# A change to a kernel

A Trainium2 kernel in Tile. Each change is traced through the code before it is run; then its result is given, and at the end why.

## The inputs

From the reference program:

~~~python
D_MODEL = 1024
BATCH = 1
SEQ = 256
DEPTH = 2
N_A_LAYERS = DEPTH // 2
N_B_LAYERS = DEPTH - N_A_LAYERS
HEAD_DIM = 64
SB_HEADS = D_MODEL // HEAD_DIM
SWA_Q_HEADS = D_MODEL // HEAD_DIM
SWA_KV_HEADS = 4
SWA_GROUP = SWA_Q_HEADS // SWA_KV_HEADS
WINDOW = 128
Q_BLOCK = 128
D_FF = 2816
ROPE_THETA = 10000.0
RMS_EPS = 1e-6
FFN_RES_SCALE = 0.5
kernel_name = "yoco_stickbreak_swa_sink_macaron"
_drawn_inputs = setup_inputs
def setup_inputs(seed: int = 0) -> dict:
    key = jax.random.key(seed)
    ks = jax.random.split(key, 20)
    f32 = jnp.float32
    def w(k, shape, fan_in):
        return jax.random.normal(k, shape, f32) * (fan_in ** -0.5)
    def gain(k, shape):
        return 1.0 + 0.02 * jax.random.normal(k, shape, f32)
    return {
        "x": jax.random.normal(ks[0], (BATCH, SEQ, D_MODEL), f32),
        "ffn1_norm": gain(ks[1], (DEPTH, D_MODEL)),
        "ffn1_w_in": w(ks[2], (DEPTH, D_MODEL, 2 * D_FF), D_MODEL),
        "ffn1_w_out": w(ks[3], (DEPTH, D_FF, D_MODEL), D_FF),
        "mix_norm": gain(ks[4], (DEPTH, D_MODEL)),
        "ffn2_norm": gain(ks[5], (DEPTH, D_MODEL)),
        "ffn2_w_in": w(ks[6], (DEPTH, D_MODEL, 2 * D_FF), D_MODEL),
        "ffn2_w_out": w(ks[7], (DEPTH, D_FF, D_MODEL), D_FF),
        "sb_w_qkv": w(ks[8], (N_A_LAYERS, D_MODEL, 3 * SB_HEADS * HEAD_DIM), D_MODEL),
        "sb_w_o": w(ks[9], (N_A_LAYERS, SB_HEADS * HEAD_DIM, D_MODEL), SB_HEADS * HEAD_DIM),
        "kv_norm": gain(ks[10], (D_MODEL,)),
        "kv_w": w(ks[11], (D_MODEL, 2 * SWA_KV_HEADS * HEAD_DIM), D_MODEL),
        "swa_w_q": w(ks[12], (N_B_LAYERS, D_MODEL, SWA_Q_HEADS * HEAD_DIM), D_MODEL),
        "swa_sinks": 0.5 * jax.random.normal(ks[13], (N_B_LAYERS, SWA_Q_HEADS), f32),
        "swa_w_o": w(ks[14], (N_B_LAYERS, SWA_Q_HEADS * HEAD_DIM, D_MODEL), SWA_Q_HEADS * HEAD_DIM),
        "final_norm": gain(ks[15], (D_MODEL,)),
    }
def setup_inputs(seed=0):
    import zlib
    import numpy as np
    out = dict(_drawn_inputs(seed))
    spreads = {}
    factors = {'ffn1_norm': 4.679,
     'mix_norm': 4.036,
     'ffn2_norm': 5.643,
     'kv_norm': 8.0,
     'swa_sinks': 31.089,
     'final_norm': 8.177}
    for name, (base, spread) in spreads.items():
        noise = np.random.default_rng([zlib.crc32(name.encode()), seed]).standard_normal(out[name].shape)
        drawn = base * np.exp(spread * noise) if base else spread * noise
        out[name] = __import__('jax').numpy.asarray(drawn.astype(out[name].dtype))
    for name, factor in factors.items():
        out[name] = (out[name] * factor).astype(out[name].dtype)
    return out
~~~

## The kernel

This version passes the check below. Lines that stand in the diff are not repeated here, as marked.

~~~python
from contextlib import ExitStack
import concourse.bass as bass
import concourse.tile as tile
from concourse import bass_utils, mybir
from concourse.masks import make_identity
from concourse._compat import with_exitstack
F32 = mybir.dt.float32
F32R = mybir.dt.float32r
BF16 = mybir.dt.bfloat16
AF = mybir.ActivationFunctionType
ALU = mybir.AluOpType
AX = mybir.AxisListType
P = 128
D = 1024
KD = D // P
NT = 2
S = NT * P
DFF = 2816
KF = DFF // P
HD = 64
H = 16
# ... lines 22 to 28 stand in the diff
    tc: tile.TileContext,
    x, ffn1_norm, ffn1_w_in, ffn1_w_out, mix_norm, ffn2_norm, ffn2_w_in, ffn2_w_out,
    sb_w_qkv, sb_w_o, kv_norm, kv_w, swa_w_q, swa_sinks, swa_w_o, final_norm,
    rope, out,
):
    nc = tc.nc
    PE, ACT, DVE, POOL = nc.tensor, nc.scalar, nc.vector, nc.gpsimd
    def sb(name, bufs, **kw):
        return ctx.enter_context(tc.tile_pool(name=name, bufs=bufs, **kw))
    const = sb("const", 1)
    hpool = sb("hpool", 1)
    npool = sb("npool", 2)
    xtp = sb("xtp", 1)
    rawp = sb("rawp", 3)
    pairp = sb("pairp", 5)
    kvp = sb("kvp", 1)
    psum = sb("psum", 3, space=bass.MemoryType.PSUM)
    def big(name):
# ... lines 47 to 52 stand in the diff
        hi = pairp.tile([P, a, b], F32R, name="w_hi", tag="hi")
        lo = pairp.tile([P, a, b], F32R, name="w_lo", tag="lo")
        st = a // pieces
        for i in range(0, a, st):
            sl = slice(i, i + st)
# ... lines 58 to 72 stand in the diff
    POOL.tensor_copy(out=identb, in_=ident)
    mhalf = const.tile([P, 1], F32, name="mhalf")
    POOL.memset(mhalf, -0.5)
    def triangle(name, base, sign, value, dt):
        f = const.tile([P, P], F32, name=name + "_f", tag="tri_f", bufs=2)
        POOL.memset(f, 0.0)
        POOL.affine_select(out=f, in_=f, compare_op=ALU.is_ge, fill=value, base=base,
                           pattern=[[-sign, P]], channel_multiplier=sign)
        m = const.tile([P, P], dt, name=name)
        POOL.tensor_copy(out=m, in_=f)
        return m
    mask_sb = triangle("mask_sb", -1, -1, NEG, BF16)
    mask_own = triangle("mask_own", 0, 1, NEG, BF16)
    mask_prev = triangle("mask_prev", -1, -1, NEG, BF16)
    ntri = triangle("ntri", -1, -1, -1.0, F32R)
    onesf = const.tile([P, P], F32, name="onesf", tag="tri_f", bufs=2)
# ... lines 89 to 98 stand in the diff
            sl = slice(j * 512, (j + 1) * 512)
            junk = npool.tile([P, 512], BF16, name="junk", tag="junk", bufs=1)
            ACT.activation(out=junk, in_=h[t][:, sl], func=AF.Square, scale=1.0 / 32.0,
                           accum_out=ssq[:, j:j + 1])
        base = npool.tile([P, 1], F32, name="base", tag="base", bufs=4)
        DVE.scalar_tensor_tensor(out=base, in0=ssq[:, 0:1], scalar=EPS, in1=ssq[:, 1:2],
                                 op0=ALU.add, op1=ALU.add)
        rstd = npool.tile([P, 1], F32, name="rstd", tag="rstd", bufs=4)
        POOL.tensor_tensor(out=rstd, in0=base, in1=mhalf, op=ALU.pow)
        return rstd
    def scaled(t, rstd, g):
        xn = npool.tile([P, D], F32, name="xn", tag="xn")
        for j in range(2):
            sl = slice(j * 512, (j + 1) * 512)
            DVE.scalar_tensor_tensor(out=xn[:, sl], in0=h[t][:, sl], scalar=rstd, in1=g[:, sl],
                                     op0=ALU.mult, op1=ALU.mult)
        return xn
# ... lines 116 to 147 stand in the diff
            ts_ = slice(t * P, (t + 1) * P)
# ... lines 149 to 289 stand in the diff
        DVE.tensor_mul(out=tmp[:, :, 0:32], in0=src[:, :, 32:64], in1=sin[:, :, 0:32])
        DVE.tensor_mul(out=tmp[:, :, 32:64], in0=src[:, :, 0:32], in1=sin[:, :, 32:64])
        DVE.tensor_mul(out=dst, in0=src, in1=cos)
# ... lines 293 to 432 stand in the diff
def _rope():
    import numpy as np
    half = HD // 2
    inv = (10000.0 ** (-np.arange(half, dtype=np.float64) / half)).astype(np.float32)
    ang = (np.arange(S, dtype=np.float32)[:, None] * inv[None, :]).astype(np.float64)
    cos = np.concatenate([np.cos(ang)] * 2, axis=1)
    sin = np.concatenate([-np.sin(ang), np.sin(ang)], axis=1)
    return np.ascontiguousarray(np.stack([cos, sin, cos / 8, sin / 8], axis=1).astype(np.float32))
def kernel(**inputs):
    import numpy as _np
    import concourse.bacc as _bacc
    import concourse.tile as _tile
    from concourse import mybir as _mybir
    from concourse.bass_utils import run_bass_kernel_spmd as _run
    nc = _bacc.Bacc("TRN2", target_bir_lowering=False, num_devices=1)
    arrays, args = {}, []
    given = [(name, inputs[name]) for name in _INS] + [("rope", _rope())]
    for name, a in given:
        a = _np.ascontiguousarray(a)
        arrays[f"in_{name}_dram"] = a
        args.append(nc.dram_tensor(f"in_{name}_dram", a.shape, _mybir.dt.from_np(a.dtype), kind="ExternalInput").ap())
    for i, (shape, dtype) in enumerate(_OUTS):
        dt = _mybir.dt.from_np(_np.dtype(dtype))
        args.append(nc.dram_tensor(f"out_{i}_dram", shape, dt, kind="ExternalOutput").ap())
    with _tile.TileContext(nc) as tc:
        kernel_body(tc, *args)
    r = _run(nc, [arrays], core_ids=[0])
    return r.results[0]["out_0_dram"]
~~~

## The check

Each version is built for the chip and then run in the instruction-level simulator with its race detector on. The run must end, and the outputs must be finite and agree with the reference within bounds. A version can fail by a data race, a semaphore race, a deadlock, NaN or inf, wrong values, a read of memory that it has not written, or a refusal by the build. The simulator fills memory that was never written with NaN and refuses most reads of bytes that still belong to an earlier tile. Tile gives a tile its slot at its first write; tiles of one tag take their slots in the order in which the code first writes them, while other ready work may be reordered; a deadlock over slots is found when the kernel is built.

## Change 1, to the kernel above

~~~diff
--- before.py
+++ after.py
@@ -22,7 +22,9 @@
 KVH = 4
 EPS = 1e-6
 NEG = -1.0e30
-TAIL = 6
+AHEAD = 3000
+ORDER_FFN = [(t, [k]) for k in range(KF - 6) for t in range(NT)] + [(t, list(range(KF - 6, KF))) for t in range(NT)]
+ORDER_O = [(0, [0, 1, 2, 3, 4, 5]), (1, [0, 1]), (0, [6, 7]), (1, [2, 3, 4, 5, 6, 7])]
 @with_exitstack
 def kernel_body(
     ctx: ExitStack,
@@ -47,6 +49,41 @@
         return psum.tile([P, 2, 512], F32, name=name, tag="big", bufs=3)
     def tp(name):
         return psum.tile([P, 512], F32, name=name, tag="tp", bufs=2)
+    class Weave:
+        def __init__(self):
+            self.time, self.chains, self.inside = 0.0, [], False
+        def spend(self, ns):
+            self.time += ns
+            if not self.inside:
+                for c in list(self.chains):
+                    while c in self.chains and c[0] <= self.time:
+                        self.step(c)
+        def step(self, c):
+            was, self.inside = self.inside, True
+            try:
+                with tc.high_priority(offset=AHEAD):
+                    c[0] = self.time + next(c[1])
+            except StopIteration:
+                self.chains.remove(c)
+            self.inside = was
+        def start(self, gen):
+            c = [self.time, gen]
+            self.chains.append(c)
+            self.step(c)
+            return c
+        def wait(self, *cs):
+            while any(c in self.chains for c in cs):
+                c = min(self.chains, key=lambda c: c[0])
+                self.time = max(self.time, c[0])
+                self.step(c)
+        def until(self, *cs):
+            while any(c in self.chains for c in cs):
+                yield 200
+    weave = Weave()
+    def mm(ps, lhsT, rhs, start, stop, passes=1):
+        PE.matmul(ps, lhsT=lhsT, rhs=rhs, start=start, stop=stop, skip_group_check=True)
+    def cols(n, passes=1):
+        weave.spend(passes * max(n, 256) / 2.4)
     def weights(src, a, b, pieces=2):
         raw = rawp.tile([P, a, b], F32, name="raw", tag="raw")
         nc.sync.dma_start(out=raw, in_=src)
@@ -58,15 +95,14 @@
             ACT.copy(out=hi[:, sl], in_=raw[:, sl])
             DVE.tensor_sub(out=lo[:, sl], in0=raw[:, sl], in1=hi[:, sl].bitcast(F32))
         return hi, lo
-    h = []
-    for t in range(NT):
-        ht = hpool.tile([P, D], F32, name=f"h{t}")
-        nc.scalar.dma_start(out=ht, in_=x[0, t * P:(t + 1) * P, :])
-        h.append(ht)
     def gain(vec):
         g = npool.tile([P, D], F32, name="gain", tag="gain")
         nc.scalar.dma_start(out=g, in_=vec.unsqueeze(0).to_broadcast([P, D]))
         return g
+    h = [hpool.tile([P, D], F32, name=f"h{t}") for t in range(NT)]
+    nc.sync.dma_start(out=h[0], in_=x[0, 0:P, :])
+    g_first = npool.tile([P, D], F32, name="gain", tag="gain")
+    nc.sync.dma_start(out=g_first, in_=ffn1_norm[0].unsqueeze(0).to_broadcast([P, D]))
     ident = const.tile([P, P], F32, name="ident")
     make_identity(nc, ident)
     identb = const.tile([P, P], BF16, name="identb")
@@ -89,10 +125,6 @@
     POOL.memset(onesf, -1.0)
     nones = const.tile([P, P], F32R, name="nones")
     POOL.tensor_copy(out=nones, in_=onesf)
-    sinks = const.tile([P, H], F32, name="sinks")
-    nc.scalar.dma_start(out=sinks, in_=swa_sinks[0].unsqueeze(0).to_broadcast([P, H]))
-    rp = const.tile([P, NT, 4, HD], F32, name="rp")
-    nc.scalar.dma_start(out=rp, in_=rope.rearrange("(t p) c d -> p t c d", p=P))
     def rstd_of(t):
         ssq = npool.tile([P, 2], F32, name="ssq", tag="ssq", bufs=4)
         for j in range(2):
@@ -116,32 +148,53 @@
     def split_to(hi, lo, src):
         ACT.copy(out=hi, in_=src)
         DVE.tensor_sub(out=lo, in0=src, in1=hi.bitcast(F32))
+    def transposes(ps, srcs):
+        for i, src in enumerate(srcs):
+            PE.transpose(out=ps[:, i * P:(i + 1) * P], in_=src, identity=ident)
+            cols(P)
+    def quarters(ps):
+        return ps.rearrange("p (a b) -> p a b", a=4)
     def transposed(t, xn, xh, xl):
         ts_ = slice(t * P, (t + 1) * P)
         for j in range(2):
             ps = tp("xT_ps")
-            for i in range(4):
-                k = 4 * j + i
-                PE.transpose(out=ps[:, i * P:(i + 1) * P], in_=xn[:, k * P:(k + 1) * P], identity=ident)
-            split_to(xh[:, 4 * j:4 * j + 4, ts_], xl[:, 4 * j:4 * j + 4, ts_],
-                     ps.rearrange("p (a b) -> p a b", a=4))
+            transposes(ps, [xn[:, k * P:(k + 1) * P] for k in range(4 * j, 4 * j + 4)])
+            split_to(xh[:, 4 * j:4 * j + 4, ts_], xl[:, 4 * j:4 * j + 4, ts_], quarters(ps))
     def mm3(ps, lh, ll, rh, rl, first, last):
-        PE.matmul(ps, lhsT=lh, rhs=rh, start=first, stop=False, skip_group_check=True)
-        PE.matmul(ps, lhsT=lh, rhs=rl, start=False, stop=False, skip_group_check=True)
-        PE.matmul(ps, lhsT=ll, rhs=rh, start=False, stop=last, skip_group_check=True)
+        mm(ps, lh, rh, first, False)
+        mm(ps, lh, rl, False, False)
+        mm(ps, ll, rh, False, last)
+        cols(ps.shape[-1], 3)
     def new_xT(pool, name):
-        return (pool.tile([P, KD, S], F32R, name=name + "_h"),
-                pool.tile([P, KD, S], F32R, name=name + "_l"))
-    def out_proj(ah, al, nk, w, scale, after):
+        return (pool.tile([P, KD, S], F32R, name=name + "_h", bufs=1),
+                pool.tile([P, KD, S], F32R, name=name + "_l", bufs=1))
+    def by_k(w):
+        return w.rearrange("(k p) n -> p k n", p=P)
+    def weights512(wv, c):
+        return [weights(wv[:, 4 * i:4 * i + 4, c:c + 512], 4, 512) for i in range(2)]
+    def dense512(ps, t, xT_, w):
+        xh, xl = xT_
+        ts_ = slice(t * P, (t + 1) * P)
+        for k in range(KD):
+            wh, wl = w[k // 4]
+            mm3(ps, xh[:, k, ts_], xl[:, k, ts_], wh[:, k % 4], wl[:, k % 4], k == 0, k == KD - 1)
+    def dense_T(ps, pairs, fs, xT_):
+        xh, xl = xT_
+        for j, (wh, wl) in enumerate(pairs):
+            for k in range(KD):
+                mm3(ps[:, j * S:(j + 1) * S], wh[:, k, fs], wl[:, k, fs], xh[:, k], xl[:, k],
+                    j == 0 and k == 0, k == KD - 1)
+    def out_proj(ah, al, nk, w, scale, after, order, ready=None):
         acc = [None, None]
         wt = {}
-        wv = w.rearrange("(k p) n -> p k n", p=P)
-        def load(k):
+        wv = by_k(w)
+        def mms(t, k):
             if k not in wt:
                 hi, lo = weights(wv[:, k:k + 2, :], 2, D)
                 for i in range(2):
                     wt[k + i] = (hi[:, i], lo[:, i])
-        def mms(t, k):
+            if ready:
+                weave.wait(*ready(k))
             if acc[t] is None:
                 acc[t] = big(f"acc{t}")
             wh, wl = wt[k]
@@ -149,141 +202,153 @@
             for j in range(2):
                 ns = slice(j * 512, (j + 1) * 512)
                 mm3(acc[t][:, j], ah[:, k, ts_], al[:, k, ts_], wh[:, ns], wl[:, ns], k == 0, k == nk - 1)
-        tail = nk - TAIL
-        for k in range(tail):
-            load(k)
-            for t in range(NT):
-                mms(t, k)
-        for k in range(tail, nk):
-            load(k)
-        for t in range(NT):
-            for k in range(tail, nk):
-                mms(t, k)
+        def finish(t):
             for j in range(2):
                 sl = slice(j * 512, (j + 1) * 512)
                 DVE.scalar_tensor_tensor(out=h[t][:, sl], in0=acc[t][:, j], scalar=scale, in1=h[t][:, sl],
                                          op0=ALU.mult, op1=ALU.add)
-            after(t)
-    def ffn(pool, xT, w_in, w_out, after):
-        xh, xl = xT
+            yield from after(t)
+        chains = []
+        for t, ks in order:
+            for k in ks:
+                mms(t, k)
+            if ks[-1] == nk - 1:
+                chains.append(weave.start(finish(t)))
+        return chains
+    def ffn(pool, xT_, made, w_in, w_out, after):
         hh = pool.tile([P, KF, S], F32R, name="hT_h")
         hl = pool.tile([P, KF, S], F32R, name="hT_l")
-        wv = w_in.rearrange("(k p) n -> p k n", p=P)
-        gw = [weights(wv[:, 4 * i:4 * i + 4, 0:512], 4, 512) for i in range(2)]
-        uw = [weights(wv[:, 4 * i:4 * i + 4, DFF:DFF + 512], 4, 512) for i in range(2)]
-        for t in range(NT):
+        wv = by_k(w_in)
+        gw = weights512(wv, 0)
+        uw = weights512(wv, DFF)
+        def act(t, ps):
             ts_ = slice(t * P, (t + 1) * P)
-            ps = big("gu")
-            for j, w in enumerate((gw, uw)):
-                for k in range(KD):
-                    wh, wl = w[k // 4]
-                    mm3(ps[:, j], xh[:, k, ts_], xl[:, k, ts_], wh[:, k % 4], wl[:, k % 4], k == 0, k == KD - 1)
             sg = pool.tile([P, 512], F32, name="sg0", tag="sg0", bufs=1)
             ACT.activation(out=sg, in_=ps[:, 0], func=AF.Silu)
             DVE.tensor_mul(out=sg, in0=sg, in1=ps[:, 1])
+            yield 2200
             tps = tp("hT_ps")
-            for i in range(4):
-                PE.transpose(out=tps[:, i * P:(i + 1) * P], in_=sg[:, i * P:(i + 1) * P], identity=ident)
-            split_to(hh[:, 0:4, ts_], hl[:, 0:4, ts_], tps.rearrange("p (a b) -> p a b", a=4))
-        for c in range(512, DFF, 256):
-            gh, gl = weights(wv[:, :, c:c + 256], KD, 256)
-            uh, ul = weights(wv[:, :, DFF + c:DFF + c + 256], KD, 256)
+            transposes(tps, [sg[:, i * P:(i + 1) * P] for i in range(4)])
+            split_to(hh[:, 0:4, ts_], hl[:, 0:4, ts_], quarters(tps))
+        for t in range(NT):
+            weave.wait(made[t])
+            ps = big("gu")
+            dense512(ps[:, 0], t, xT_, gw)
+            dense512(ps[:, 1], t, xT_, uw)
+            c = weave.start(act(t, ps))
+        for i in range(512, DFF, 256):
+            pairs = (weights(wv[:, :, i:i + 256], KD, 256), weights(wv[:, :, DFF + i:DFF + i + 256], KD, 256))
             for b in range(2):
-                f = c // P + b
-                fs = slice(b * P, (b + 1) * P)
+                f = i // P + b
                 ps = tp("gu_ps")
-                for j, (wh, wl) in enumerate(((gh, gl), (uh, ul))):
-                    o = ps[:, j * S:(j + 1) * S]
-                    for k in range(KD):
-                        mm3(o, wh[:, k, fs], wl[:, k, fs], xh[:, k], xl[:, k], j == 0 and k == 0, k == KD - 1)
+                dense_T(ps, pairs, slice(b * P, (b + 1) * P), xT_)
                 sg = pool.tile([P, S], F32, name="sg", tag="sg", bufs=2)
                 ACT.activation(out=sg, in_=ps[:, 0:S], func=AF.Silu)
                 DVE.tensor_mul(out=sg, in0=sg, in1=ps[:, S:2 * S])
                 split_to(hh[:, f], hl[:, f], sg)
-        out_proj(hh, hl, KF, w_out, 0.5, after)
+        weave.wait(c)
+        return out_proj(hh, hl, KF, w_out, 0.5, after, ORDER_FFN)
     xT = new_xT(xtp, "xT")
     def norm_into(g, xT_):
         def after(t):
-            transposed(t, scaled(t, rstd_of(t), g), *xT_)
+            xn = scaled(t, rstd_of(t), g)
+            yield 4500
+            transposed(t, xn, *xT_)
+            yield 1600
         return after
     def av(ops, par, w, v):
         rs = slice(par * HD, (par + 1) * HD)
         for i in range(2):
             vs = v(i)
-            PE.matmul(ops[rs, i * S:(i + 1) * S], lhsT=vs[0], rhs=w[:, i * S:(i + 1) * S],
-                      start=(i == 0), stop=False, skip_group_check=True)
-            PE.matmul(ops[rs, i * S + P:(i + 1) * S], lhsT=vs[1],
-                      rhs=w[:, 512 + i * P:512 + (i + 1) * P], start=False, stop=(i == 1),
-                      skip_group_check=True)
-    def stick_breaking(pool, oh, ol):
-        xh, xl = xT
-        wv = sb_w_qkv[0].rearrange("(k p) n -> p k n", p=P)
-        vw = [[weights(wv[:, 4 * i:4 * i + 4, 2 * D + 512 * j:2 * D + 512 * (j + 1)], 4, 512) for i in range(2)]
-              for j in range(2)]
-        v = []
-        for t in range(NT):
-            ts_ = slice(t * P, (t + 1) * P)
-            ps = big("v_ps")
-            for j in range(2):
-                for k in range(KD):
-                    wh, wl = vw[j][k // 4]
-                    mm3(ps[:, j], xh[:, k, ts_], xl[:, k, ts_], wh[:, k % 4], wl[:, k % 4], k == 0, k == KD - 1)
-            vt = pool.tile([P, D], F32, name=f"v{t}", bufs=1)
-            ACT.copy(out=vt[:, 0:512], in_=ps[:, 0])
-            DVE.tensor_copy(out=vt[:, 512:D], in_=ps[:, 1])
-            v.append(vt)
+            mm(ops[rs, i * S:(i + 1) * S], vs[0], w[:, i * S:(i + 1) * S], i == 0, False)
+            mm(ops[rs, i * S + P:(i + 1) * S], vs[1], w[:, 512 + i * P:512 + (i + 1) * P], False, i == 1)
+            cols(384, 4)
+    def two(ap):
+        return ap.rearrange("p (i q) -> p i q", i=2)
+    def twice(m):
+        return m.unsqueeze(1).to_broadcast([P, 2, P])
+    def stick_breaking(pool, oh, ol, made):
+        wv = by_k(sb_w_qkv[0])
+        v = [pool.tile([P, D], F32, name=f"v{t}", bufs=1) for t in range(NT)]
+        table = []
+        def values(j):
+            w = weights512(wv, 2 * D + 512 * j)
+            for t in range(NT):
+                weave.wait(made[t])
+                ps = tp("v_ps")
+                dense512(ps, t, xT, w)
+                ACT.copy(out=v[t][:, 512 * j:512 * (j + 1)], in_=ps)
+            have.append(j)
+        ops = [None] * 4
+        have = []
+        def heads(g, par, qT, kT):
+            n = 2 * g + par
+            yield 700
+            if n >= 2:
+                yield from weave.until(chains[n - 2])
+            rs = slice(par * HD, (par + 1) * HD)
+            z = big("z")
+            for i in range(2):
+                mm(z[:, 0, i * S:(i + 1) * S], kT[rs, i, 0:P], qT[rs, i, :], i == 0, False)
+            for i in range(2):
+                mm(z[:, 1, i * P:(i + 1) * P], kT[rs, i, P:S], qT[rs, i, P:S], i == 0, False)
+            mm(two(z[:, 0])[:, :, 0:P], identb, twice(mask_sb), False, False)
+            mm(two(z[:, 1, 0:S]), identb, twice(mask_sb), False, True)
+            cols(768, 4)
+            cols(512)
+            zf = z.rearrange("p a b -> p (a b)")[:, 0:768]
+            e = pool.tile([P, 768], F32, name="e")
+            if not table:
+                table.append(tc.keep_in_program_order(ACT.preload_act_table_set("natural_log_exp_and_others")))
+            ACT.activation(out=e, in_=zf, func=AF.Abs)
+            with tc.issue_after(table[0].ins):
+                ACT.activation(out=e, in_=e, func=AF.Exp, scale=-1.0)
+            ACT.activation(out=e, in_=e, func=AF.Ln, bias=1.0)
+            DVE.scalar_tensor_tensor(out=e, in0=zf, scalar=0.0, in1=e, op0=ALU.max, op1=ALU.add)
+            sh = pool.tile([P, 768], F32R, name="sp_h")
+            sl = pool.tile([P, 768], F32R, name="sp_l")
+            DVE.tensor_copy(out=sh, in_=e)
+            DVE.tensor_sub(out=sl, in0=e, in1=sh.bitcast(F32))
+            yield 6000
+            for s_ in (sh, sl):
+                mm(z[:, 0], ntri, s_[:, 0:512], False, False)
+                mm(two(z[:, 0])[:, :, P:S], nones, two(s_[:, 512:768]), False, s_ is sl)
+                mm(z[:, 1, 0:S], ntri, s_[:, 512:768], False, s_ is sl)
+                cols(1024)
+            ACT.activation(out=e, in_=zf, func=AF.Exp)
+            yield 1500
+            while len(have) <= g // 2:
+                yield 200
+            if par == 0:
+                ops[g] = tp("o_ps")
+            else:
+                yield from weave.until(chains[n - 1])
+            av(ops[g], par, e, lambda i: [v[t][:, (4 * g + 2 * i + par) * HD:(4 * g + 2 * i + par + 1) * HD]
+                                          for t in range(NT)])
+            if par == 1:
+                split_to(oh[:, 2 * g:2 * g + 2], ol[:, 2 * g:2 * g + 2], two(ops[g]))
+                yield 1500
+        chains = []
+        values(0)
         for g in range(4):
-            qh, ql = weights(wv[:, :, 256 * g:256 * (g + 1)], KD, 256)
-            kh, kl = weights(wv[:, :, D + 256 * g:D + 256 * (g + 1)], KD, 256)
+            if g == 3:
+                values(1)
+            pairs = (weights(wv[:, :, 256 * g:256 * (g + 1)], KD, 256),
+                     weights(wv[:, :, D + 256 * g:D + 256 * (g + 1)], KD, 256))
             qT = pool.tile([P, 2, S], F32, name="qT")
             kT = pool.tile([P, 2, S], F32, name="kT")
             for b in range(2):
-                fs = slice(b * P, (b + 1) * P)
                 ps = tp("qk_ps")
-                for j, (wh, wl) in enumerate(((qh, ql), (kh, kl))):
-                    o = ps[:, j * S:(j + 1) * S]
-                    for k in range(KD):
-                        mm3(o, wh[:, k, fs], wl[:, k, fs], xh[:, k], xl[:, k], j == 0 and k == 0, k == KD - 1)
+                dense_T(ps, pairs, slice(b * P, (b + 1) * P), xT)
                 ACT.mul(out=qT[:, b], in_=ps[:, 0:S], mul=0.125)
                 DVE.tensor_copy(out=kT[:, b], in_=ps[:, S:2 * S])
-            ops = tp("o_ps")
             for par in range(2):
-                rs = slice(par * HD, (par + 1) * HD)
-                z = big("z")
-                for i in range(2):
-                    PE.matmul(z[:, 0, i * S:(i + 1) * S], lhsT=kT[rs, i, 0:P], rhs=qT[rs, i, :],
-                              start=(i == 0), stop=False, skip_group_check=True)
-                for i in range(2):
-                    PE.matmul(z[:, 1, i * P:(i + 1) * P], lhsT=kT[rs, i, P:S], rhs=qT[rs, i, P:S],
-                              start=(i == 0), stop=False, skip_group_check=True)
-                mb = mask_sb.unsqueeze(1).to_broadcast([P, 2, P])
-                z0 = z[:, 0].rearrange("p (i q) -> p i q", i=2)
-                z1 = z[:, 1, 0:S].rearrange("p (i q) -> p i q", i=2)
-                PE.matmul(z0[:, :, 0:P], lhsT=identb, rhs=mb, start=False, stop=False, skip_group_check=True)
-                PE.matmul(z1, lhsT=identb, rhs=mb, start=False, stop=True, skip_group_check=True)
-                zf = z.rearrange("p a b -> p (a b)")[:, 0:768]
-                e = pool.tile([P, 768], F32, name="e")
-                ACT.activation(out=e, in_=zf, func=AF.Abs)
-                ACT.activation(out=e, in_=e, func=AF.Exp, scale=-1.0)
-                ACT.activation(out=e, in_=e, func=AF.Ln, bias=1.0)
-                DVE.scalar_tensor_tensor(out=e, in0=zf, scalar=0.0, in1=e, op0=ALU.max, op1=ALU.add)
-                sh = pool.tile([P, 768], F32R, name="sp_h")
-                sl = pool.tile([P, 768], F32R, name="sp_l")
-                DVE.tensor_copy(out=sh, in_=e)
-                DVE.tensor_sub(out=sl, in0=e, in1=sh.bitcast(F32))
-                for s_ in (sh, sl):
-                    last = s_ is sl
-                    PE.matmul(z[:, 0], lhsT=ntri, rhs=s_[:, 0:512], start=False, stop=False, skip_group_check=True)
-                    PE.matmul(z0[:, :, P:S], lhsT=nones, rhs=s_[:, 512:768].rearrange("p (i q) -> p i q", i=2),
-                              start=False, stop=last, skip_group_check=True)
-                    PE.matmul(z[:, 1, 0:S], lhsT=ntri, rhs=s_[:, 512:768], start=False, stop=last,
-                              skip_group_check=True)
-                ACT.activation(out=e, in_=zf, func=AF.Exp)
-                def vof(i):
-                    hd = 4 * g + 2 * i + par
-                    return [v[t][:, hd * HD:(hd + 1) * HD] for t in range(NT)]
-                av(ops, par, e, vof)
-            split_to(oh[:, 2 * g:2 * g + 2], ol[:, 2 * g:2 * g + 2], ops.rearrange("p (a b) -> p a b", a=2))
+                chains.append(None)
+                chains[-1] = weave.start(heads(g, par, qT, kT))
+        return chains
+    def delayed(ns, gen):
+        yield ns
+        yield from gen
     def rotary(dst, tmp, src, t, table, nh):
         cos = rp[:, t, table].unsqueeze(1).to_broadcast([P, nh, HD])
         sin = rp[:, t, table + 1].unsqueeze(1).to_broadcast([P, nh, HD])
@@ -293,140 +358,171 @@
         DVE.tensor_add(out=dst, in0=dst, in1=tmp)
     kT_s = kvp.tile([P, KVH, S], F32, name="kT_s")
     v_s = kvp.tile([P, NT, KVH * HD], F32, name="v_s")
-    def shared_kv(pool, xkv):
-        xh, xl = xkv
-        wv = kv_w.rearrange("(k p) n -> p k n", p=P)
-        w = [weights(wv[:, 4 * i:4 * i + 4, :], 4, 512) for i in range(2)]
-        for t in range(NT):
-            ts_ = slice(t * P, (t + 1) * P)
-            ps = tp("kv_ps")
-            for k in range(KD):
-                wh, wl = w[k // 4]
-                mm3(ps, xh[:, k, ts_], xl[:, k, ts_], wh[:, k % 4], wl[:, k % 4], k == 0, k == KD - 1)
+    def shared_kv(pool, xkv, made):
+        w = weights512(by_k(kv_w), 0)
+        def keys(t, ps):
             ACT.copy(out=v_s[:, t], in_=ps[:, 256:512])
             kr = pool.tile([P, KVH, 2, HD], F32, name="kr")
             tmp = pool.tile([P, KVH, HD], F32, name="kr_t")
             rotary(kr[:, :, 0, :], tmp, ps[:, 0:256].rearrange("p (n d) -> p n d", n=KVH), t, 0, KVH)
             DVE.tensor_copy(out=kr[:, :, 1, :], in_=kr[:, :, 0, :])
+            yield 2500
             tps = tp("kT_ps")
-            for g in range(KVH):
-                PE.transpose(out=tps[:, g * P:(g + 1) * P], in_=kr[:, g].rearrange("p a d -> p (a d)"),
-                             identity=ident)
-            ACT.copy(out=kT_s[:, :, ts_], in_=tps.rearrange("p (a b) -> p a b", a=KVH))
-    def sliding_window(pool, oh, ol):
-        xh, xl = xT
-        wv = swa_w_q[0].rearrange("(k p) n -> p k n", p=P)
-        qw = [[weights(wv[:, 4 * i:4 * i + 4, 512 * j:512 * (j + 1)], 4, 512) for i in range(2)] for j in range(2)]
+            transposes(tps, [kr[:, g].rearrange("p a d -> p (a d)") for g in range(KVH)])
+            ACT.copy(out=kT_s[:, :, t * P:(t + 1) * P], in_=quarters(tps))
+        chains = []
+        for t in range(NT):
+            weave.wait(made[t])
+            ps = tp("kv_ps")
+            dense512(ps, t, xkv, w)
+            chains.append(weave.start(keys(t, ps)))
+        return chains
+    def sliding_window(pool, oh, ol, made):
+        wv = by_k(swa_w_q[0])
+        qw = [weights512(wv, 512 * j) for j in range(2)]
         qT = pool.tile([P, KD, S], F32, name="qT_s", bufs=1)
+        own, prev = twice(mask_own), twice(mask_prev)
+        def queries(j, t, ps):
+            qr = pool.tile([P, 8, HD], F32, name="qr")
+            tmp = pool.tile([P, 8, HD], F32, name="qr_t")
+            rotary(qr, tmp, ps.rearrange("p (n d) -> p n d", n=8), t, 2, 8)
+            yield 3000
+            tps = tp("qT_ps")
+            transposes(tps, [qr[:, 2 * i:2 * i + 2].rearrange("p a d -> p (a d)") for i in range(4)])
+            ACT.copy(out=qT[:, 4 * j:4 * j + 4, t * P:(t + 1) * P], in_=quarters(tps))
+            yield 800
+        ops = [None] * 4
+        pts = {}
+        def heads(g, par, qs):
+            n = 2 * g + par
+            yield from weave.until(*qs)
+            while n >= 2 and n - 2 not in pts:
+                yield 200
+            rs = slice(par * HD, (par + 1) * HD)
+            z = big("zs")
+            for i in range(2):
+                mm(z[:, 0, i * S:(i + 1) * S], qT[rs, 2 * g + i, P:S], kT_s[rs, g, :], i == 0, False)
+            for i in range(2):
+                mm(z[:, 1, i * P:(i + 1) * P], qT[rs, 2 * g + i, 0:P], kT_s[rs, g, 0:P], i == 0, False)
+            z0, z1 = two(z[:, 0]), two(z[:, 1, 0:S])
+            mm(z0[:, :, 0:P], identb, prev, False, False)
+            mm(z0[:, :, P:S], identb, own, False, True)
+            mm(z1, identb, own, False, True)
+            cols(768, 4)
+            cols(768)
+            sk = sinks[:, 4 * g + par:4 * g + par + 3:2].unsqueeze(1).to_broadcast([P, 2, 2])
+            m = pool.tile([P, 2, 2], F32, name="m")
+            DVE.tensor_reduce(out=m[:, 0], in_=z0, op=ALU.max, axis=AX.X)
+            DVE.tensor_reduce(out=m[:, 1], in_=z1, op=ALU.max, axis=AX.X)
+            DVE.tensor_tensor(out=m, in0=m, in1=sk, op=ALU.max)
+            nm = pool.tile([P, 2, 2], F32, name="nm")
+            DVE.tensor_scalar(out=nm, in0=m, scalar1=-1.0, scalar2=None, op0=ALU.mult)
+            es = pool.tile([P, 2, 2], F32, name="es")
+            DVE.tensor_sub(out=es, in0=sk, in1=m)
+            sm = pool.tile([P, 2, 2], F32, name="sm")
+            e = pool.tile([P, 768], F32, name="es_p")
+            views = [(0, i, z0[:, i], e[:, i * S:(i + 1) * S]) for i in range(2)]
+            views += [(1, i, z1[:, i], e[:, 512 + i * P:512 + (i + 1) * P]) for i in range(2)]
+            for a, i, src, dst in views:
+                ACT.activation(out=dst, in_=src, func=AF.Exp, bias=nm[:, a, i:i + 1],
+                               accum_out=sm[:, a, i:i + 1])
+            ACT.activation(out=es, in_=es, func=AF.Exp)
+            DVE.tensor_add(out=sm, in0=sm, in1=es)
+            DVE.reciprocal(out=sm, in_=sm)
+            for a, i, src, dst in views:
+                DVE.tensor_scalar(out=dst, in0=dst, scalar1=sm[:, a, i:i + 1], scalar2=None, op0=ALU.mult)
+            yield 5500
+            pt = big("pt")
+            for i in range(2):
+                q0 = slice(512 + i * P, 512 + (i + 1) * P)
+                k0, k1 = slice(i * S, i * S + P), slice(i * S + P, (i + 1) * S)
+                PE.transpose(out=pt[:, 0, k0], in_=e[:, q0], identity=ident)
+                PE.transpose(out=pt[:, 0, k1], in_=e[:, k0], identity=ident)
+                PE.transpose(out=pt[:, 1, i * P:(i + 1) * P], in_=e[:, k1], identity=ident)
+                cols(768)
+            w = pool.tile([P, 768], F32, name="ws")
+            ACT.copy(out=w[:, 0:512], in_=pt[:, 0])
+            DVE.tensor_copy(out=w[:, 512:768], in_=pt[:, 1, 0:S])
+            pts[n] = True
+            yield 1300
+            if par == 0:
+                ops[g] = tp("os_ps")
+            else:
+                yield from weave.until(chains[n - 1])
+            av(ops[g], par, w, lambda i: [v_s[:, t, g * HD:(g + 1) * HD] for t in range(NT)])
+            if par == 1:
+                split_to(oh[:, 2 * g:2 * g + 2], ol[:, 2 * g:2 * g + 2], two(ops[g]))
+                yield 1500
+        qs = {}
+        chains = []
         for j in range(2):
             for t in range(NT):
-                ts_ = slice(t * P, (t + 1) * P)
+                weave.wait(made[t])
                 ps = tp("q_ps")
-                for k in range(KD):
-                    wh, wl = qw[j][k // 4]
-                    mm3(ps, xh[:, k, ts_], xl[:, k, ts_], wh[:, k % 4], wl[:, k % 4], k == 0, k == KD - 1)
-                qr = pool.tile([P, 8, HD], F32, name="qr")
-                tmp = pool.tile([P, 8, HD], F32, name="qr_t")
-                rotary(qr, tmp, ps.rearrange("p (n d) -> p n d", n=8), t, 2, 8)
-                tps = tp("qT_ps")
-                for i in range(4):
-                    PE.transpose(out=tps[:, i * P:(i + 1) * P],
-                                 in_=qr[:, 2 * i:2 * i + 2].rearrange("p a d -> p (a d)"), identity=ident)
-                ACT.copy(out=qT[:, 4 * j:4 * j + 4, ts_], in_=tps.rearrange("p (a b) -> p a b", a=4))
-            for g in (2 * j, 2 * j + 1):
-                ops = tp("os_ps")
-                for par in range(2):
-                    rs = slice(par * HD, (par + 1) * HD)
-                    z = big("zs")
-                    for i in range(2):
-                        PE.matmul(z[:, 0, i * S:(i + 1) * S], lhsT=qT[rs, 2 * g + i, P:S], rhs=kT_s[rs, g, :],
-                                  start=(i == 0), stop=False, skip_group_check=True)
-                    for i in range(2):
-                        PE.matmul(z[:, 1, i * P:(i + 1) * P], lhsT=qT[rs, 2 * g + i, 0:P], rhs=kT_s[rs, g, 0:P],
-                                  start=(i == 0), stop=False, skip_group_check=True)
-                    z0 = z[:, 0].rearrange("p (i s) -> p i s", i=2)
-                    z1 = z[:, 1, 0:S].rearrange("p (i s) -> p i s", i=2)
-                    own = mask_own.unsqueeze(1).to_broadcast([P, 2, P])
-                    prev = mask_prev.unsqueeze(1).to_broadcast([P, 2, P])
-                    PE.matmul(z0[:, :, 0:P], lhsT=identb, rhs=prev, start=False, stop=False, skip_group_check=True)
-                    PE.matmul(z0[:, :, P:S], lhsT=identb, rhs=own, start=False, stop=True, skip_group_check=True)
-                    PE.matmul(z1, lhsT=identb, rhs=own, start=False, stop=True, skip_group_check=True)
-                    hA = 4 * g + par
-                    sk = sinks[:, hA:hA + 3:2]
-                    m = pool.tile([P, 2, 2], F32, name="m")
-                    DVE.tensor_reduce(out=m[:, 0], in_=z0, op=ALU.max, axis=AX.X)
-                    DVE.tensor_reduce(out=m[:, 1], in_=z1, op=ALU.max, axis=AX.X)
-                    sk2 = sk.unsqueeze(1).to_broadcast([P, 2, 2])
-                    DVE.tensor_tensor(out=m, in0=m, in1=sk2, op=ALU.max)
-                    nm = pool.tile([P, 2, 2], F32, name="nm")
-                    DVE.tensor_scalar(out=nm, in0=m, scalar1=-1.0, scalar2=None, op0=ALU.mult)
-                    es = pool.tile([P, 2, 2], F32, name="es")
-                    DVE.tensor_sub(out=es, in0=sk2, in1=m)
-                    ACT.activation(out=es, in_=es, func=AF.Exp)
-                    sm = pool.tile([P, 2, 2], F32, name="sm")
-                    e = pool.tile([P, 768], F32, name="es_p")
-                    views = [(0, i, z0[:, i], e[:, i * S:(i + 1) * S]) for i in range(2)]
-                    views += [(1, i, z1[:, i], e[:, 512 + i * P:512 + (i + 1) * P]) for i in range(2)]
-                    for a, i, src, dst in views:
-                        ACT.activation(out=dst, in_=src, func=AF.Exp, bias=nm[:, a, i:i + 1],
-                                       accum_out=sm[:, a, i:i + 1])
-                    DVE.tensor_add(out=sm, in0=sm, in1=es)
-                    DVE.reciprocal(out=sm, in_=sm)
-                    for a, i, src, dst in views:
-                        DVE.tensor_scalar(out=dst, in0=dst, scalar1=sm[:, a, i:i + 1], scalar2=None, op0=ALU.mult)
-                    pt = big("pt")
-                    for i in range(2):
-                        PE.transpose(out=pt[:, 0, i * S:i * S + P], in_=e[:, 512 + i * P:512 + (i + 1) * P],
-                                     identity=ident)
-                        PE.transpose(out=pt[:, 0, i * S + P:(i + 1) * S], in_=e[:, i * S:i * S + P], identity=ident)
-                        PE.transpose(out=pt[:, 1, i * P:(i + 1) * P], in_=e[:, i * S + P:(i + 1) * S],
-                                     identity=ident)
-                    w = pool.tile([P, 768], F32, name="ws")
-                    ACT.copy(out=w[:, 0:512], in_=pt[:, 0])
-                    DVE.tensor_copy(out=w[:, 512:768], in_=pt[:, 1, 0:S])
-                    av(ops, par, w, lambda i: [v_s[:, t, g * HD:(g + 1) * HD] for t in range(NT)])
-                split_to(oh[:, 2 * g:2 * g + 2], ol[:, 2 * g:2 * g + 2], ops.rearrange("p (a b) -> p a b", a=2))
+                dense512(ps, t, xT, qw[j])
+                qs[j, t] = weave.start(queries(j, t, ps))
+            for n in range(4 * j, 4 * j + 4):
+                chains.append(None)
+                chains[-1] = weave.start(heads(n // 2, n % 2, (qs[j, 0], qs[j, 1])))
+        return chains
     def phase(fn, bufs=2):
         with tc.tile_pool(name="phase", bufs=bufs, reuse_waits="tile") as pool:
-            fn(pool)
+            return fn(pool)
     def one(pool, name):
         return pool.tile([P, KD, S], F32R, name=name, bufs=1)
-    first = norm_into(gain(ffn1_norm[0]), xT)
-    for t in range(NT):
-        first(t)
-    g_next = gain(mix_norm[0])
-    phase(lambda pool: ffn(pool, xT, ffn1_w_in[0], ffn1_w_out[0], norm_into(g_next, xT)), 1)
+    first = norm_into(g_first, xT)
+    nc.sync.dma_start(out=h[1], in_=x[0, P:S, :])
+    made = [weave.start(first(t)) for t in range(NT)]
+    sinks = const.tile([P, H], F32, name="sinks")
+    rp = const.tile([P, NT, 4, HD], F32, name="rp")
+    def ffn1_a(pool):
+        def after(t):
+            yield from norm_into(g, xT)(t)
+        g = gain(mix_norm[0])
+        return ffn(pool, xT, made, ffn1_w_in[0], ffn1_w_out[0], norm_into(g, xT))
+    made = phase(ffn1_a, 1)
+    nc.scalar.dma_start(out=sinks, in_=swa_sinks[0].unsqueeze(0).to_broadcast([P, H]))
+    nc.scalar.dma_start(out=rp, in_=rope.rearrange("(t p) c d -> p t c d", p=P))
     def mix_a(pool):
         oh, ol = one(pool, "o_h"), one(pool, "o_l")
         g = gain(ffn2_norm[0])
-        stick_breaking(pool, oh, ol)
-        out_proj(oh, ol, KD, sb_w_o[0], 1.0, norm_into(g, xT))
-    phase(mix_a)
+        chains = stick_breaking(pool, oh, ol, made)
+        return out_proj(oh, ol, KD, sb_w_o[0], 1.0, norm_into(g, xT), ORDER_O, lambda k: chains[2 * (k // 2):2 * (k // 2) + 2])
+    made = phase(mix_a)
     g_ffn, g_kv = gain(ffn1_norm[1]), gain(kv_norm)
     rs = {}
     def after_a(t):
         rs[t] = rstd_of(t)
-        transposed(t, scaled(t, rs[t], g_ffn), *xT)
-    phase(lambda pool: ffn(pool, xT, ffn2_w_in[0], ffn2_w_out[0], after_a), 1)
+        xn = scaled(t, rs[t], g_ffn)
+        yield 4500
+        transposed(t, xn, *xT)
+        yield 1600
+    made = phase(lambda pool: ffn(pool, xT, made, ffn2_w_in[0], ffn2_w_out[0], after_a), 1)
     def kv(pool):
         xkv = new_xT(pool, "xkv")
-        for t in range(NT):
-            transposed(t, scaled(t, rs[t], g_kv), *xkv)
-        shared_kv(pool, xkv)
+        def into(t):
+            xn = scaled(t, rs[t], g_kv)
+            yield 1500
+            transposed(t, xn, *xkv)
+            yield 1600
+        weave.wait(*made)
+        weave.wait(*shared_kv(pool, xkv, [weave.start(into(t)) for t in range(NT)]))
     phase(kv, 1)
     g_mix = gain(mix_norm[1])
-    phase(lambda pool: ffn(pool, xT, ffn1_w_in[1], ffn1_w_out[1], norm_into(g_mix, xT)), 1)
+    made = phase(lambda pool: ffn(pool, xT, made, ffn1_w_in[1], ffn1_w_out[1], norm_into(g_mix, xT)), 1)
     def mix_b(pool):
         oh, ol = one(pool, "o_h"), one(pool, "o_l")
         g = gain(ffn2_norm[1])
-        sliding_window(pool, oh, ol)
-        out_proj(oh, ol, KD, swa_w_o[0], 1.0, norm_into(g, xT))
-    phase(mix_b)
+        chains = sliding_window(pool, oh, ol, made)
+        return out_proj(oh, ol, KD, swa_w_o[0], 1.0, norm_into(g, xT), ORDER_O, lambda k: chains[2 * (k // 2):2 * (k // 2) + 2])
+    made = phase(mix_b)
     g_fin = gain(final_norm)
     def finish(t):
         xn = scaled(t, rstd_of(t), g_fin)
         nc.sync.dma_start(out=out[0, t * P:(t + 1) * P, :], in_=xn)
-    phase(lambda pool: ffn(pool, xT, ffn2_w_in[1], ffn2_w_out[1], finish), 1)
+        return
+        yield
+    weave.wait(*phase(lambda pool: ffn(pool, xT, made, ffn2_w_in[1], ffn2_w_out[1], finish), 1))
 _INS = ['x', 'ffn1_norm', 'ffn1_w_in', 'ffn1_w_out', 'mix_norm', 'ffn2_norm', 'ffn2_w_in', 'ffn2_w_out',
         'sb_w_qkv', 'sb_w_o', 'kv_norm', 'kv_w', 'swa_w_q', 'swa_sinks', 'swa_w_o', 'final_norm']
 _OUTS = [((1, S, D), 'float32')]
~~~

### Trace

1. Hunks in order.
- Constants: `TAIL` goes; `AHEAD`, `ORDER_FFN`, `ORDER_O` come.
- `Weave`, `mm`, `cols`: a build-time clock that interleaves generators under `tc.high_priority`.
- h loads and the first gain move to the sync queue; `sinks` and `rp` are declared and loaded later.
- `transposes`, `dense512` and `dense_T` come as helpers, and `out_proj` becomes order-driven.
- `ffn`, `stick_breaking`, `shared_kv` and `sliding_window` become chains over PSUM tags "big" (3 x 2 banks) and "tp" (2 banks).
- The driver passes `made` between phases; pools close while chains are pending.

2. Orders. KF = 22, so `ORDER_FFN` gives k = 0..15 for both t, then 16..21 for t=0 and for t=1. All 22 are covered once per t, and `ks[-1] == nk - 1` fires once per t, at 21. `ORDER_O` gives t=0 0..5 then 6,7, and t=1 0,1 then 2..7; k=0 comes first on both. `wt` loads pairs. Live pairs peak at k=16..21 with three, and in `ORDER_O` with at most four. `pairp` has 5, so the hi/lo tags do not jam.

3. Can a suspended generator be re-entered? `step` sets `inside`, and `spend` steps nothing while it is set. `weave.wait` is called only from main-line code; generators use `until`. In `heads` of `stick_breaking` the first step stops at `yield 700`, before any `chains[n - 2]` is used. In `sliding_window`, `chains[n - 1]` is read only after two yields and belongs to an earlier n, so it is never the None placeholder.

4. Can `wait` spin for ever? It steps only the chains it is given. In mix_a, k=0 waits chains 0,1, k=2 waits 2,3, and so on; each chain depends on n-2 and n-1, already done or in the set. Chains 4..7 need `len(have) > 1`, and `values(1)` runs at g=3, before `out_proj`. In mix_b, chains 4,5 need `qs[1, 1]`, which is not in the waited set. It starts just before `out_proj` and is due at +3000. Each `mm3` of 512 columns spends 640 ns, two per k: the fifth call (3200) steps it, next due about 4000, and the seventh (4480) ends it. k=4 is reached after eight calls (5120), so it is finished. `qs[0, 1]` is finished during the dense work of j=1, 5120 ns per t. That margin holds.

5. ffn `weave.wait(c)` names only the t=1 act chain. The t=0 chain is due 2200 after its start, and t=1's dense work spends 16 x 640 = 10240, so its transposes have been written by then. `sg0` with bufs=1 is re-written only by act(1), after those reads. hh[:, 0:4] is complete before `out_proj`.

6. Pools closing. Pending chains after ffn or mix are `finish(t)`: acc (psum), h, npool, xT. None touches the phase pool. Heads chains, which do, are all waited through `ready(k)` for k up to 7; `kv` waits its `keys` chains. `kr` with bufs=1: keys(0) is due at 2500 and dense t=1 spends 5120, so its transposes are emitted before keys(1) writes.

7. npool. Does a gain with bufs=2 lose its data? `scaled` runs before the first yield in `norm_into` and `after_a`, so each gain is fully read when its chain starts. Live at once: g_ffn and g_kv, two. g_kv is read in `into(t)` before `gain(mix_norm[1])`. xn: `kv` calls `weave.wait(*made)` before new xn tiles; elsewhere two are pending at most. `rs[t]` is set in the first step, before `kv`.

8. "big" slots. Stick: z of n comes after chain n-2, so two z plus acc0 make three. acc1 may be requested while z6 and z7 live; z6 is freed by its own Exp, which needs only matmuls on z6 and sp tiles. Nothing holding z needs another big tile. Window: zs is freed by the four Exp reads, then pt is taken, so a chain never holds one while taking the other. With acc0 and acc1 open, the third slot still passes z7, pt6, pt7 in turn.

9. "tp" slots. `ops[g]` holds one from par 0's av to par 1's split. Could `ops[g+1]` be opened while `ops[g]` and a qk_ps are open? It then waits for qk_ps or `ops[g]`. qk_ps needs weights, xT and slots for `qT` and `kT`, and chain 2g+1 needs no further tp. In the window, z4 may come before pt3 in big order and needs qT of j=1, which needs tp. `ops[1]` holds one slot; the other is released by `ops[0]`, because pt1 is emitted before z3 (`n - 2 not in pts`). q_ps and qT_ps then pass through it one by one. No cycle appears.

10. Accumulation bits. `av` starts with i==0 on rows 0-63 or 64-127. The Trainium skill's PSUM page says a first matmul clears the bank only over the quadrants written. Par 0 and par 1 use different quadrants, so interleaving them into one bank spoils neither, and i=1 overwrites with clear bits. The `v_ps`, `qk_ps` and z banks each serve one group set; other chains write other banks.

11. Values and shapes. `two` splits 512 into 2x256 and 768-512 into 2x128, as the removed views did. `v[t]` half 0 serves heads 0..7 (g=0,1), half 1 serves g=2,3; `while len(have) <= g // 2` orders the writes before the reads in code. Moving `Exp` of `es` after the four Exps leaves `sm + es` intact, since es is written by `tensor_sub` first.

12. `sinks` and `rp`: tiles declared before ffn1_a, DMA written after it, first read in `kv` and mix_b. `g_first` and h[0] are loaded before `first(0)`; h[1]'s DMA precedes `first(1)`. The final `finish` has an unreachable `yield` and so is a generator; its chain ends in the first step inside `weave.start`, so `weave.wait(*phase(...))` finds nothing pending.

13. Space. No phase tile grows: v0, v1, qT, kT, e, sp_h and sp_l keep sizes and bufs. Names such as `keep_in_program_order`, `preload_act_table_set` and `high_priority` are builder calls whose behaviour the printed lines do not show. The preload precedes the first Abs; the Trainium skill's ScalarE page puts exp and ln together in `natural_log_exp_and_others`. `issue_after` takes `table[0].ins` on ACT and adds an order to an earlier instruction, which cannot close a cycle by itself.

14. Weighing. The riskiest new access is the shared "tp"/"big" ring under interleaved chains, closed by `yield from weave.until(chains[n - 2])` and the `pts` gate. The remaining risk is a slot deadlock. No fault was found on the printed lines; the forecast is a pass.

Verdict before the run: it passes the check (chance of passing: 80 in 100).

### Result

The version passed the check.

## Why change 1 passed

A near version read memory that it had not written, or went out of bounds:

~~~text
RuntimeError: Attempt to read data for sbuf tensor v1_1864 (id: 178) accessed memory that's potentially conflicting with
  - hT_l_162 (line 220, id: 42)
~~~

From that version to this one:

~~~diff
--- before.py
+++ after.py
@@ -279,5 +279,7 @@
                 dense512(ps, t, xT, w)
                 ACT.copy(out=v[t][:, 512 * j:512 * (j + 1)], in_=ps)
+            have.append(j)
         ops = [None] * 4
+        have = []
         def heads(g, par, qT, kT):
             n = 2 * g + par
@@ -316,4 +318,6 @@
             ACT.activation(out=e, in_=zf, func=AF.Exp)
             yield 1500
+            while len(have) <= g // 2:
+                yield 200
             if par == 0:
                 ops[g] = tp("o_ps")
~~~

The fragile place is the second half of `v0` and `v1` in `stick_breaking`. `values(0)` fills columns 0 to 511, and `values(1)` fills 512 to 1023 only when the main line reaches `g == 3`. Chains of g=2 are already running then, and their `av` reads columns 512 to 767. `weave.spend` can step such a chain in the middle of `values(1)`. `while len(have) <= g // 2` holds g=2 and g=3 until `have.append(j)` has run twice, which is after both `ACT.copy` writes of both halves are in the code. Tile can order a read behind a write only if the write was traced first.

The near version lacks the gate and the `have` list that feeds it, four lines in all. The least delay from the start of the first g=2 chain to its `av` is 700 + 6000 + 1500 = 8200. `values(1)` spends 5120 for t=0 and 5120 for t=1. So the chain likely reached `av` during the t=1 products, with the `v0` half written and the `v1` half not. The message names `v1_1864` and the older tile `hT_l_162` from the first ffn pool, which fits; the exact pair of instructions is not printed. The deciding rule, that bytes of an earlier tile may not be read before the new tile writes them, is the checker's, shown by the message.

On a chip. No chip run of this version is shown, and a pass in the simulator leaves that open.

The trace in hindsight. The forecast was right. Step 11 decided it: it put heads 0 to 7 in half 0, g=2 and g=3 in half 1, and named the `have` gate.

Step 4 is false in "the seventh (4480) ends it". The resumed step issues four transposes, each `cols(P)` at 256 / 2.4, about 427 in all. The clock is then about 3627, and the sixth call brings it to about 4267, past the due time 4000. The margin before k=4 only grows.

Step 4 is also false in "It steps only the chains it is given". `wait` takes `c = min(self.chains, key=lambda c: c[0])`, the earliest of all pending chains; the chains it is given only decide when the loop stops. A wait for chains 4 and 5 would therefore step `qs[1, 1]` too, and the version does not depend on the margin that step 4 computes.

Step 14 called the "tp"/"big" ring the riskiest access; the near run shows that the late half of `v` was one as well. The pass settles the slot deadlock doubt of step 14 and the builder calls left open in step 13, for this build only.

To carry over. When build-time generators interleave with a main line that fills a tile in parts, find for each reader which part it takes and check that a gate holds the reader until that part's write has been traced, rather than relying on estimated delays.
